# A change to a kernel

A Trainium2 kernel in raw Bass. Each change is traced through the code before it is run; then its result is given, and at the end why.

## The inputs

From the reference program:

~~~python
D_MODEL = 1024
BATCH = 1
SEQ = 1024
DEPTH = 1
D_HEAD = 64
N_HEADS_TOTAL = D_MODEL // D_HEAD
D_MIX = N_HEADS_TOTAL * D_HEAD
N_HEADS_DSA = N_HEADS_TOTAL // 2
N_HEADS_FOX = N_HEADS_TOTAL - N_HEADS_DSA
N_IDX_HEADS = 4
D_IDX = 64
TOP_K_MAX = 256
ROPE_THETA = 500000.0
ROT_DIM = D_HEAD // 4
ROT_DIM_IDX = D_IDX // 4
D_FF = ((8 * D_MODEL // 3 + 255) // 256) * 256
BLOCK_Q_FOX = 128
BLOCK_Q_DSA = 64
N_MOD = 6
RMS_EPS = 1e-6
SPLIT_SIZES = (
    N_HEADS_DSA * D_HEAD,
    N_HEADS_DSA * D_HEAD,
    N_HEADS_DSA * D_HEAD,
    N_IDX_HEADS * D_IDX,
    D_IDX,
    N_IDX_HEADS,
    N_HEADS_FOX * D_HEAD,
    N_HEADS_FOX * D_HEAD,
    N_HEADS_FOX * D_HEAD,
    N_HEADS_FOX,
)
D_IN = int(sum(SPLIT_SIZES))
SPLIT_POINTS = [int(v) for v in np.cumsum(SPLIT_SIZES)[:-1]]
kernel_name = "hymba_dsa_fox_adaln_block"
_drawn_inputs = setup_inputs
def setup_inputs(seed: int = 0) -> dict:
    key = jax.random.key(seed)
    ks = jax.random.split(key, 16)
    f32 = jnp.float32
    nrm = lambda k, shape, s: jax.random.normal(k, shape, f32) * s
    x = jax.random.normal(ks[0], (BATCH, SEQ, D_MODEL), f32)
    c = jax.random.normal(ks[1], (BATCH, D_MODEL), f32)
    offset = jax.random.randint(ks[2], (BATCH, 1), 0, 1024, dtype=jnp.int32)
    positions = (offset + jnp.arange(SEQ, dtype=jnp.int32)[None, :]).astype(jnp.int32)
    return {
        "x": x,
        "c": c,
        "positions": positions,
        "ada_w": nrm(ks[3], (DEPTH, D_MODEL, N_MOD * D_MODEL), 0.5 * D_MODEL ** -0.5),
        "ada_b": nrm(ks[4], (DEPTH, N_MOD * D_MODEL), 0.02),
        "norm_attn_g": 1.0 + nrm(ks[5], (DEPTH, D_MODEL), 0.02),
        "w_in": nrm(ks[6], (DEPTH, D_MODEL, D_IN), D_MODEL ** -0.5),
        "b_forget": 2.0 + nrm(ks[7], (DEPTH, N_HEADS_FOX), 0.5),
        "dsa_norm_g": 1.0 + nrm(ks[8], (DEPTH, N_HEADS_DSA * D_HEAD), 0.02),
        "fox_norm_g": 1.0 + nrm(ks[9], (DEPTH, N_HEADS_FOX * D_HEAD), 0.02),
        "w_out": nrm(ks[10], (DEPTH, D_MIX, D_MODEL), D_MIX ** -0.5),
        "norm_ffn_g": 1.0 + nrm(ks[11], (DEPTH, D_MODEL), 0.02),
        "w_gate": nrm(ks[12], (DEPTH, D_MODEL, D_FF), D_MODEL ** -0.5),
        "w_up": nrm(ks[13], (DEPTH, D_MODEL, D_FF), D_MODEL ** -0.5),
        "w_down": nrm(ks[14], (DEPTH, D_FF, D_MODEL), D_FF ** -0.5),
        "final_norm_g": 1.0 + nrm(ks[15], (D_MODEL,), 0.02),
    }
def setup_inputs(seed=0):
    import zlib
    import numpy as np
    out = dict(_drawn_inputs(seed))
    spreads = {}
    factors = {'norm_attn_g': 4.594,
     'dsa_norm_g': 8.0,
     'fox_norm_g': 8.0,
     'norm_ffn_g': 8.0,
     'final_norm_g': 2.867}
    for name, (base, spread) in spreads.items():
        noise = np.random.default_rng([zlib.crc32(name.encode()), seed]).standard_normal(out[name].shape)
        drawn = base * np.exp(spread * noise) if base else spread * noise
        out[name] = __import__('jax').numpy.asarray(drawn.astype(out[name].dtype))
    for name, factor in factors.items():
        out[name] = (out[name] * factor).astype(out[name].dtype)
    return out
~~~

## The kernel

This version passes the check below. Parts that the changes do not touch are left out, as marked.

~~~python
from contextlib import ExitStack
import numpy as np
import concourse.bass as bass
from concourse import mybir
F32 = mybir.dt.float32
F32R = mybir.dt.float32r
I32 = mybir.dt.int32
ALU = mybir.AluOpType
ACT = mybir.ActivationFunctionType
P = 128
SEQ = 1024
D = 1024
TT = SEQ // P
KT = D // P
DH = 64
NH = 8
# ... lines 17 to 25 left out
BANK = 512
# ... lines 27 to 41 left out
NC = len(CHUNK_COL)
PIECES = 4
N_PROJ = NC * PIECES
N_OUT = KT
FIRST_TOPK = TOPK // P
UNITS = 2 * NH * TT
def sel_off(t):
    return P * t * (t + 1) // 2
def proj_order():
    order = [("front",), ("angles",)] + [("tile", 0, t) for t in range(TT // 2 + 2, TT)]
    between = {(1, t): [("item", m) for m in items] for t, items in ((1, (0, 1)), (2, (2,)), (3, (3,)), (4, (4,)))}
    first_score = TT + 6
    scored = {divmod(first_score + at, TT): FIRST_TOPK + i for i, at in enumerate(SCORE_TILES)}
    between[(1, 5)] = [("gates",)]
    step, at = 0, first_score + COUNT_TILE
    between[divmod(at, TT)] = [("forget",)]
    while step < BISECT:
        here = between.setdefault(divmod(at, TT), [])
        for _ in range(1 + (at % 3 == 0)):
            if step < BISECT:
                here.append(("count", step))
                step += 1
        at += 1
    for ch in range(1, NC):
        for t in range(TT):
            if (ch, t) in scored:
                for half in range(2):
                    order += [("tile", ch, t, half), ("score", scored[ch, t], half)]
            else:
                order.append(("tile", ch, t))
            order += between.get((ch, t), [])
    return order
# ... lines 74 to 82 left out
CHOICE_LATE = {TT * hd + t: 1 for hd, tiles in enumerate(CHOICE_TILES) for t in tiles}
MOD_TILES = {hd: (6, 7) if hd < 6 else (1, 2, 6, 7) for hd in (*range(4, 12), 13)}
MOD_AT = [(hd, t) for hd, tiles in MOD_TILES.items() for t in tiles]
MOD_SLOT = [n % 2 if n < 4 else (n + 2) % 4 if n < 28 else 2 + n % 2 for n in range(4 * KT)]
MOD_PREV = [max((m for m in range(n) if MOD_SLOT[m] == MOD_SLOT[n]), default=None) for n in range(4 * KT)]
MOD_USES = [MOD_SLOT[:n + 1].count(MOD_SLOT[n]) for n in range(4 * KT)]
MOD_BASE = (0, 0, 2, 2)
V_PARTS = 2
# ... lines 91 to 102 stand in the diff
Y_GROUPS = [(k, half) for ks in (range(KT // 2, KT), range(KT // 2)) for half in range(2) for k in ks]
CHOICE_OPS = 8
CHOICE_EARLY = 5 * CHOICE_OPS
# ... lines 106 to 109 left out
VALUES = (3, 6)
QK_BASE = {1: 0, 2: 1, 4: 2, 5: 3}
# ... lines 112 to 121 left out
def products():
    order = []
    for i in range(PAIRS):
        if i == 0:
            for first, last in ((0, 2), (2, 4), (4, 5), (5, 6), (6, N_FORM)):
                for mat in range(2):
                    order += [(i, mat, f) for f in FORMS[first:last]]
        else:
            for mat in range(2):
                order += [(i, mat, f) for f in FORMS]
    return order
SEQ_FF = products()
AT_FF = {key: m for m, key in enumerate(SEQ_FF)}
SUMS = [m for m, key in enumerate(SEQ_FF) if LEFT[key[2]][1]]
# ... lines 136 to 151 left out
GA_BASE = 4 * [16] + 2 * [8 * (N_PROJ - PIECES)]
GB_BASE = 4 * [32] + 2 * [8 * KT]
GB_TARGET = []
for _m in range(N_DOWN):
    GB_TARGET.append((GB_TARGET[_m - DOWN_RAW_B] if _m >= DOWN_RAW_B else GB_BASE[_m]) + (32 if _m in DOWN_SUMS else 16))
GU_BASE = dict(zip(DOWN, 2 * [8 * (NC - 1) * TT] + [16 * MOD_SLOT.count(0), 16 * MOD_SLOT.count(1)] + 2 * [64 * V_PARTS] + [16]))
def done_first(t):
    return slice(BANK, D) if t < TT // 2 else slice(0, BANK)
def done_last(t):
    return slice(0, BANK) if t < TT // 2 else slice(BANK, D)
# ... lines 162 to 165 left out
def halves(n):
    return [(b, min(BANK, n - b)) for b in range(0, n, BANK)]
def transposes_plan():
    order = []
    for s in range(LAST_STEP):
        if s in ANGLE_UNITS:
            order.append(("C", ANGLE_UNITS.index(s)))
        if s in MOD_UNITS:
# ... lines 174 to 182 stand in the diff
def build(nc, x, c, positions, ada_w, ada_b, norm_attn_g, w_in, b_forget, dsa_norm_g, fox_norm_g,
          w_out, norm_ffn_g, w_gate, w_up, w_down, final_norm_g, out):
    x, c, positions, out = x[0], c[0], positions[0], out[0]
    ada_w, ada_b, w_in, w_out = ada_w[0], ada_b[0], w_in[0], w_out[0]
    w_gate, w_up, w_down = w_gate[0], w_up[0], w_down[0]
    qk_dram = nc.dram_tensor("qk_scratch", (len(TURNED), GW, SEQ), F32, kind="Internal").ap()
    v_dram = nc.dram_tensor("v_scratch", (len(VALUES), SEQ, GW), F32, kind="Internal").ap()
    cum_dram = nc.dram_tensor("cum_scratch", (2, NH, SEQ), F32, kind="Internal").ap()
    x1_dram = nc.dram_tensor("x1_scratch", (SEQ, D), F32, kind="Internal").ap()
    g2_dram = nc.dram_tensor("g2_scratch", (1, D), F32, kind="Internal").ap()
# ... lines 193 to 203 stand in the diff
        def alloc(stack, name, shape, dt=F32):
            return stack.enter_context(nc.sbuf_tensor(name, shape, dt))
        def at(kb, name, shape, dt=F32):
# ... lines 207 to 210 left out
        ident = alloc(ctx, "ident", [P, P])
# ... lines 212 to 215 left out
        gains = vecT[:, 3 * KT:6 * KT].rearrange("p (a k) -> p a k", a=3)
# ... lines 217 to 258 left out
        O = at(0, "O", [P, TT, D])
        g1b = at(32, "g1b", [P, D])
        QT = [at(kb, f"QT{i}", [P, SEQ], F32R) for i, kb in enumerate((180, 40, 52))]
        KA = [at(kb, f"KA{i}", [P, SEQ], F32R) for i, kb in enumerate((184, 44, 56))]
        KB = [at(kb, f"KB{i}", [P, SEQ], F32R) for i, kb in enumerate((188, 48, 60))]
# ... lines 264 to 286 left out
        wo_late = {3: at(120, "wolate3", [P, D]), 2: at(52, "wolate2", [P, D])}
        yh = at(40, "yh", [P, KT, SEQ], F32R)
        yl = at(72, "yl", [P, KT, SEQ], F32R)
# ... lines 290 to 314 left out
        PS = ctx.enter_context(nc.psum_tensor("PS", [P, 8, BANK], F32))
# ... lines 316 to 347 left out
        qkv_in = [sem(f"qkv_in{i}") for i in range(2)]
# ... lines 349 to 372 left out
        w_ready = sem("w_ready")
# ... lines 374 to 408 left out
        lg_done = sem("lg_done")
        ex_done = sem("ex_done")
        tp_pe = sem("tp_pe")
        tp_ev = sem("tp_ev")
# ... lines 413 to 418 stand in the diff
        md_ev = sem("md_ev")
        yroot = sem("yroot")
        yrstd = sem("yrstd")
        yn_ok = sem("yn_ok")
        yt_pe = sem("yt_pe")
        yt_hi = sem("yt_hi")
        yt_lo = sem("yt_lo")
# ... lines 426 to 450 left out
        gu_out = dict(zip(DOWN, (*stage_out, *mod_in[0:2], *qkv_in, cum_out)))
# ... lines 452 to 461 left out
        def low_done(engine, m):
            by_v = sum(e <= m for e in DOWN_BY_V)
# ... lines 464 to 478 left out
        for n in range(PIECES, N_PROJ):
# ... lines 480 to 486 left out
        def _(sp):
            def load_piece(n):
                ch, j = divmod(n, PIECES)
                if n >= PIECES + 2:
                    sp.wait_ge(w_ready, n - 1)
                w = IDXW if ch == 0 else GW
                held = raw0[:, n, 0:2 * w] if ch == 0 else raw[:, n % 2, 0:2 * w]
                done = raw0_in[n] if ch == 0 else raw_in[n % 2]
                dst = held.rearrange("p (a n) -> p a n", a=2)
                src = w_in[2 * j * P:(2 * j + 2) * P, :].rearrange("(a p) n -> p a n", p=P)
                w0 = IDXW - NH if ch == 0 else GW
                sp.dma_start(dst[:, :, 0:w0], src[:, :, CHUNK_COL[ch]:CHUNK_COL[ch] + w0]).then_inc(done, 16)
                if ch == 0:
                    sp.dma_start(dst[:, :, w0:w], src[:, :, COL_F:COL_F + NH]).then_inc(done, 16)
# ... lines 501 to 528 left out
            def load_values(p):
                cols = slice((p % 4) * 2 * DH, (p % 4 + 1) * 2 * DH)
                if p >= 2:
                    sp.wait_ge(pv_pe, N_GROUP * (p - 1))
                for part in range(V_PARTS):
                    tiles = slice(part * TT // V_PARTS, (part + 1) * TT // V_PARTS)
                    src = v_dram[p // 4].rearrange("(t p) n -> p t n", p=P)[:, tiles, cols]
                    sp.dma_start(Vn[p % 2][:, tiles, :], src).then_inc(qkv_in[p % 2], 16)
# ... lines 537 to 553 left out
            for ch in range(1, NC):
# ... lines 555 to 564 left out
                for t in range(TT):
                    q = TT * (ch - 1) + t
                    sp.wait_ge(pj_ev, TT * ch + t + 1)
                    if ch in TURNED:
                        f, half = divmod(t, 2)
                        dst = qk_dram[QK_BASE[ch], f * P:(f + 1) * P, half * BANK:(half + 1) * BANK]
                    else:
                        dst = v_dram[VALUES.index(ch), t * P:(t + 1) * P, :]
                    sp.dma_start(dst, stage[:, q % 2, :]).then_inc(stage_out[q % 2], 16)
# ... lines 574 to 590 left out
            def load_out(e):
                k = WO_ORDER[e]
                if k in wo_late:
                    sp.wait_ge(w_ready, N_PROJ + e - 1)
                    sp.wait_ge(qk_pe, (2 * NH - 1) * TT)
                    sp.dma_start(wo_late[k][:], w_out[k * P:(k + 1) * P, :]).then_inc(wo_in[e % 2], 16)
                    return
                if e >= 2:
                    sp.wait_ge(w_ready, N_PROJ + e - 1)
# ... lines 600 to 609 left out
            for hd in range(2 * NH - 2):
# ... lines 611 to 630 left out
                if hd == 3:
                    sp.wait_ge(md_ms, 2)
                    for i, dst in enumerate((g1b[0:1, :], mod23[0:1, 0, :], mod23[0:1, 1, :])):
                        sp.dma_start(dst, ada_b[(2 + i) * D:(3 + i) * D].rearrange("(a n) -> a n", a=1)
# ... lines 635 to 638 left out
                while n_mod < sum(h <= hd + 1 for h, _ in MOD_AT):
# ... lines 640 to 643 left out
            sp.wait_ge(pv_pe, N_PAIR * N_GROUP)
            def load_ff(i, mat, n):
                col = (2 * i + n) * P
                src = (w_gate, w_up)[mat][:, col:col + P].rearrange("(k p) n -> p k n", p=P)
# ... lines 648 to 654 stand in the diff
                    sp.wait_ge(yt_pe, 12 + t)
                sp.dma_start(O[:, t, :], x[t * P:(t + 1) * P, :]).then_inc(x_tile[t], 16)
            sp.wait_ge(g2_out, 16)
            load_ff(0, 1, 1)
            for t in range(TT):
                sp.wait_ge(x1_ok, 2 * t + 2)
                sp.dma_start(x1_dram[t * P:(t + 1) * P, :], O[:, t, :]).then_inc(x_tile[t], 16)
            sp.wait_ge(h2_pe, 2 * TT)
            load_ff(0, 1, 0)
            def load_down(m):
# ... lines 665 to 677 left out
                for e, part in enumerate(RIGHT[form][0:2]):
# ... lines 679 to 682 left out
            def store_sums(i):
                for e, f in enumerate(GU_ORDER):
                    sp.wait_ge(gs_ok, len(GU_ORDER) * i + e + 1)
                    sp.dma_start(gu_dram[int(f) - 1, i], GS[f][:]).then_inc(gu_out[f], 16)
            for i in range(PAIRS):
# ... lines 688 to 697 left out
                for f, (q, e) in GU_ALONE.items():
# ... lines 699 to 722 left out
        def _(pool):
            pool.memset(ident[:], 0.0).then_inc(const_st, 1)
# ... lines 725 to 729 left out
            pool.affine_select(out=ident[:], in_=ident[:], compare_op=ALU.not_equal, fill=1.0, base=0,
# ... lines 731 to 744 left out
            for n in range(N_PROJ):
# ... lines 746 to 757 left out
                held = raw0[:, n, 0:2 * w] if ch == 0 else raw[:, n % 2, 0:2 * w]
                split(n, hi[:, 0:2 * w], lo[:, 0:2 * w], held, rounded=ch == 0).then_inc(w_ready, 1)
            pool.wait_ge(pj_pe, (NC - 1) * TT)
            pool.wait_ge(w_ready, N_PROJ)
# ... lines 762 to 767 left out
            def prepare(hd):
# ... lines 769 to 777 left out
                low, rows = (CK[0:DH, b, :], slice(0, DH)) if hd < NH else (KB[i][:], slice(0, P))
                pool.tensor_tensor(low, Kd[rows, :], KA[i][rows, :].bitcast(F32), ALU.subtract).then_inc(k_lo, 1)
            def rotate(part):
# ... lines 781 to 787 stand in the diff
                    pool.wait_ge(rope_d, 2)
                    for i in range(2):
                        pool.tensor_tensor(RX[i][:], RX[i][:], cos[:], ALU.mult).then_inc(rope_d, 1)
# ... lines 791 to 794 left out
            def split_out(k):
# ... lines 796 to 806 left out
                else:
                    pool.wait_ge(pv_pe, N_PAIR * N_GROUP - (k == 3))
                src = wo_late[k][:] if k in wo_late else adar[:, e % 2, :]
                split(N_PROJ + e, wo[k][:, 0, :], wo[k][:, 1, :], src).then_inc(w_ready, 1)
# ... lines 811 to 814 left out
            for i, angle in enumerate((cosT, sinT)):
                pool.tensor_copy(spread[i][:], angle[:].unsqueeze(2).to_broadcast([P, TT, REPS, HALF])).then_inc(spread_ok, 1)
            for hd in range(2 * NH):
                if 1 <= hd and hd + 1 < 2 * NH:
                    prepare(hd + 1)
                    if hd + 1 in ROPE_HEADS:
                        rotate(ROPE_HEADS.index(hd + 1))
                    if hd == 3:
# ... lines 823 to 829 stand in the diff
                        split_out(k)
            for k in WO_ORDER[-len(wo_late):]:
                split_out(k)
# ... lines 833 to 893 left out
        def _(act):
# ... lines 895 to 900 left out
            def first_norm(half):
# ... lines 902 to 909 left out
                act.activation(stat[:, 1, cols], stat[:, 0, cols], ACT.Sqrt, bias=epsc[:], scale=1.0 / D).then_inc(root_ok, 1)
            def first_turned(half, first, stop):
                for k in range(first, stop):
# ... lines 913 to 917 left out
                    act.activation(hf1[:, g % 4, :], PS[:, 4 + g % 4, :], ACT.Identity, bias=shiftB[:, 0, k:k + 1],
                                   scale=scaleA[:, 0, k:k + 1]).then_inc(nt_act, 1)
                    if k % 2:
                        act.activation(hh[:, k, cols], PS[:, 4 + g % 4, :], ACT.Identity, bias=shiftB[:, 0, k:k + 1],
                                       scale=scaleA[:, 0, k:k + 1]).then_inc(nt_hi_a, 1)
            act.wait_ge(const_st, 5)
            def first_scaled(half):
                act.wait_ge(rstd_ok, half + 1)
                for t in range(half * TT // 2, (half + 1) * TT // 2):
                    act.activation(xs[:, t, :], xs[:, t, :], ACT.Identity, scale=rstd[:, 0, t:t + 1]).then_inc(xn_ok, 1)
# ... lines 928 to 952 left out
            def evac_item(m):
                for half in range(2):
# ... lines 955 to 957 left out
                    dst = kai[:, cols] if m == 0 else qti[:, m - 1, cols]
                    act.copy(dst, PS[:, 4 + g % 4, :]).then_inc(ix_ev, 1)
# ... lines 960 to 1011 left out
            def evac_group(g):
                n = group_no[g]
                act.wait_ge(tp_pe, n + 1)
                src = PS[:, 4 + n % 2, :]
                if g[0] == "C":
# ... lines 1017 to 1021 left out
                    act.copy(turnF[i][:, half * BANK:(half + 1) * BANK], src).then_inc(tp_ev, 1)
                elif g[0] == "M":
                    i = g[1]
                    if i < 4:
                        act.copy((g1b[:], mod23[:, 0, :])[i // 2][:, (i % 2) * BANK:(i % 2 + 1) * BANK], src).then_inc(tp_ev, 1)
                    else:
                        part = slice(4 * (i - 4), 4 * (i - 3))
                        act.copy(modc[:, part], src[:, 0:4]).then_inc(tp_ev, 1)
                else:
# ... lines 1031 to 1033 left out
                    first, w = halves(P * (t + 1))[b]
                    if hd % 2 == 0:
                        held = N_GROUP * (p - 1) + e + 1
                    else:
                        held = N_GROUP * p + e - 1 if e >= 2 else N_GROUP * (p - 1) + e + 3
                    if held > 0:
                        act.wait_ge(pv_pe, held)
                    j0, j1 = first // P, (first + w) // P
                    if hd % 2 == 0 and t == 1:
                        act.copy(pt_write(hd, t, 0, 1), src[:, 0:P])
                        act.copy(pt_write(hd, t, 1, 2), src[:, P:2 * P]).then_inc(tp_ev, 1)
                    elif j1 - j0 == 1:
                        act.copy(pt_write(hd, t, j0, j1), src[:, 0:w]).then_inc(tp_ev, 1)
                    else:
                        act.copy(pt_write(hd, t, j0, j1), src[:, 0:w].rearrange("p (j c) -> p j c", c=P)).then_inc(tp_ev, 1)
            def evac_output(p, half):
                act.wait_ge(pv_pe, N_GROUP * p + 2 * half + 2)
                act.copy(O[:, 4 * half:4 * half + 4, pair_cols(p)], PS[:, 6 + half, :].rearrange("p (t c) -> p t c", c=P)
                         ).then_inc(ot_ok, 1)
            def expo(u):
                n = P * (u % TT + 1)
                act.wait_ge(lg_done, u + 1)
                act.activation(LP[:, u % 3, 0:n], LP[:, u % 3, 0:n], ACT.Exp, bias=nmin[:, u:u + 1], scale=-1.0,
                               accum_out=sums[:, u:u + 1]).then_inc(ex_done, 1)
            def roots(kind):
# ... lines 1059 to 1064 stand in the diff
                    evac_group(("C", ANGLE_UNITS.index(s)))
                if s in MOD_UNITS:
# ... lines 1067 to 1087 stand in the diff
                    act.wait_ge(h2_pe, 2 * (t - 1))
                act.activation(xn2[:, t % 2, :], O[:, t, :], ACT.Square, accum_out=stat[:, 0, t:t + 1]).then_inc(h2_sq, 1)
                act.wait_ge(h2_sq, t + 1)
                act.activation(stat[:, 1, t:t + 1], stat[:, 0, t:t + 1], ACT.Sqrt, bias=epsc[:],
                               scale=1.0 / D).then_inc(h2_root, 1)
            def scale2(t):
# ... lines 1094 to 1098 left out
                for kh in range(2):
                    g = 2 * t + kh
                    act.wait_ge(h2_pe, g + 1)
                    for i in range(4):
                        k = 4 * kh + i
                        last = act.activation(F[half][:, k, tt * P:(tt + 1) * P], PS[:, 6 + g % 2, i * P:(i + 1) * P],
                                              ACT.Identity, bias=shiftB[:, 1, k:k + 1], scale=scaleA[:, 1, k:k + 1])
# ... lines 1106 to 1122 left out
            act.wait_ge(yt_lo, 2 * KT)
# ... lines 1124 to 1133 left out
            def copies(m):
                i, mat, form = SEQ_FF[m]
                C = (Cg, Cu)[mat]
                src = PS[:, m % N_SLOT, :]
                done = copied[mat]
# ... lines 1139 to 1157 left out
                if form == "2":
                    act.copy(C["21"][:], src).then_inc(done, 1)
                    act.mul(C["22"][:], src, -1.0).then_inc(done, 1)
                else:
                    act.copy(C["11" if form == "4" else "12"][:], src).then_inc(done, 1)
# ... lines 1163 to 1211 left out
            def last_root(t, bias):
                act.wait_ge(fin_sq, n_square[0])
                act.activation(stat[:, 1, t:t + 1], stat[:, 0, t:t + 1], ACT.Sqrt, bias=bias,
                               scale=1.0 / D).then_inc(fin_root, 1)
# ... lines 1216 to 1229 left out
            def last_scale(t):
# ... lines 1231 to 1233 left out
                act.activation(v, v, ACT.Identity, scale=rstd[:, 3, t:t + 1]).then_inc(fin_half, 1)
# ... lines 1235 to 1243 left out
        def _(dve):
# ... lines 1245 to 1287 left out
            dve.tensor_tensor(scaleA[:, 0, :], modT[:, KT:2 * KT], gains[:, 0, :], ALU.mult).then_inc(mod1_ok, 1)
# ... lines 1289 to 1318 left out
            for dst, a, b in ((tm[0], x1, co), (tm[1], x2, si), (tm[2], x2, co), (tm[3], x1, si)):
                dve.tensor_tensor(dst, a, b, ALU.mult).then_inc(ir_st, 1)
# ... lines 1321 to 1520 left out
            def biased(u):
                hd, t = divmod(u, TT)
                n = P * (t + 1)
                if u >= 3:
                    last = len(halves(P * ((u - 3) % TT + 1))) - 1
                    dve.wait_ge(tp_pe, group_no[("T", u - 3, last)] + 1)
                if hd < NH:
                    dve.wait_ge(strip_ok, 4)
                    bias = strip[:, SEQ - n:]
                else:
                    if t >= FIRST_TOPK:
                        dve.wait_ge(tk_done, t - FIRST_TOPK + 1)
                    bias = sel[:, sel_off(t):sel_off(t + 1)]
                dve.wait_ge(qk_pe, u + 1)
                b = 2 * (u % 2)
                v = PS[:, b:b + 2, :].rearrange("p a b -> p (a b)")[:, 0:n]
                dve.tensor_tensor_reduce(out=LP[:, u % 3, 0:n], in0=v, in1=bias, scale=1.0, scalar=3e38,
                                         op0=ALU.add, op1=ALU.min, accum_out=nmin[:, u:u + 1]).then_inc(lg_done, 1)
            sums_of = [g1b[:], mod23[:, 0, :], mod23[:, 1, :], mod23[:, 0, :]]
            def modulation(n):
# ... lines 1541 to 1545 left out
                dve.wait_ge(mod_in[MOD_SLOT[n]], MOD_BASE[MOD_SLOT[n]] + 16 * MOD_USES[n])
                if n >= 1:
                    dve.wait_ge(md_done, n)
# ... lines 1549 to 1562 stand in the diff
                if part != (1, 0) or t:
                    dve.wait_ge(ysum, n_sq[0])
                v = O[:, t, col:col + width]
                dve.tensor_tensor_reduce(out=junk[:, 0:width], in0=v, in1=v, scale=1.0, scalar=0.0, op0=ALU.mult,
# ... lines 1567 to 1570 left out
            def scaled(t, kind):
                v = O[:, t, kind * GW:(kind + 1) * GW]
                r = kind * TT + t
                dve.tensor_scalar(v, v, rstd[:, 1, r:r + 1], None, ALU.mult).then_inc(yn_ok, 1)
            LATE = 2 * DH
# ... lines 1576 to 1584 stand in the diff
                    square(t, GW, GW, (2, 1))
# ... lines 1586 to 1591 stand in the diff
                    dve.reciprocal(rstd[:, 1, TT:2 * TT], stat[:, 3, TT:2 * TT]).then_inc(yrstd, 1)
                    dve.wait_ge(yrstd, 1)
                if (hd, t) in MOD_AT:
                    modulation(MOD_AT.index((hd, t)))
                advance(CHOICE_LATE.get(s, 0))
            def y_low(g):
                k, half = Y_GROUPS[g]
                cols = slice(half * BANK, (half + 1) * BANK)
# ... lines 1600 to 1617 stand in the diff
            for g in range(KT // 2, KT // 2 + 2):
                y_low(g)
            dve.wait_ge(yroot, 2)
# ... lines 1621 to 1624 left out
            for g in range(KT // 2 + 2, KT):
                y_low(g)
            for t in range(TT // 2, TT):
                scaled(t, 0)
            for g in range(KT, 2 * KT):
                y_low(g)
            n_st = [0]
            def halves_of(t):
                half, tt = divmod(t, TT // 2)
                rows, cols = slice(t * P, (t + 1) * P), slice(tt * P, (tt + 1) * P)
                upper, lower = F[half][:, 0:KT // 2, cols], F[half][:, KT // 2:KT, cols]
                hi = [yh[:, 0:KT // 2, rows], yh[:, KT // 2:KT, rows]]
                lo = [yl[:, 0:KT // 2, rows], yl[:, KT // 2:KT, rows]]
# ... lines 1638 to 1653 left out
            def x_both(e, part):
                a, b = ((0, KT // 2), (0, 0), (KT // 2, KT // 2))[e]
                cols = slice(part * 2 * P, (part + 1) * 2 * P)
# ... lines 1657 to 1662 left out
            for s in range(TT + 1):
                if s < TT:
                    t = s
                    dve.wait_ge(x_tile[t], 32)
                    for nh in range(2):
                        q = 2 * t + nh
                        cols = slice(nh * BANK, (nh + 1) * BANK)
# ... lines 1670 to 1672 left out
                        dve.tensor_tensor(O[:, t, cols], PS[:, q % 4, :], O[:, t, cols], ALU.add).then_inc(x1_ok, 1)
# ... lines 1674 to 1680 left out
                    dve.tensor_scalar(xn2[:, t % 2, :], O[:, t, :], rstd[:, 2, t:t + 1], None, ALU.mult).then_inc(h2_xn, 1)
# ... lines 1682 to 1688 left out
            def combine(m):
                i, mat, form = SEQ_FF[m]
                C = (Cg, Cu)[mat]
                src = PS[:, m % N_SLOT, :]
                acted, done = copied[mat], combined[mat]
# ... lines 1694 to 1696 left out
                if form == "4":
                    dve.wait_ge(acted, 4 * i + 3)
                    dve.tensor_tensor(C["21"][:], src, C["21"][:], ALU.add).then_inc(done, 1)
                elif form == "3":
                    dve.wait_ge(acted, 4 * i + 4)
                    dve.tensor_tensor(C["22"][:], src, C["22"][:], ALU.add).then_inc(done, 1)
                elif form == "5":
                    dve.wait_ge(acted, 4 * i + 4)
                    dve.tensor_tensor(C["12"][:], src, C["12"][:], ALU.add).then_inc(done, 1)
                    dve.tensor_tensor(C["11"][:], C["11"][:], src, ALU.subtract).then_inc(done, 1)
                elif form == "1":
                    dve.wait_ge(done, 8 * i + 4)
                    dve.tensor_tensor(C["22"][:], src, C["22"][:], ALU.add).then_inc(done, 1)
                    dve.tensor_tensor(C["11"][:], src, C["11"][:], ALU.add).then_inc(done, 1)
                elif form == "6":
                    dve.wait_ge(done, 8 * i + 5)
                    dve.tensor_tensor(C["22"][:], src, C["22"][:], ALU.add).then_inc(done, 1)
                else:
                    dve.wait_ge(done, 8 * i + 6)
                    dve.tensor_tensor(C["11"][:], src, C["11"][:], ALU.add).then_inc(done, 1)
# ... lines 1717 to 1850 left out
        def _(pe):
# ... lines 1852 to 1869 left out
            pe.transpose(PS[:, 2, 0:6 * KT], vecs[:], ident[0:6 * KT, 0:6 * KT]).then_inc(vec_pe, 1)
# ... lines 1871 to 1877 left out
            def tile(ch, t, part=None, rows_of=None):
# ... lines 1879 to 1886 left out
                for k in rows_of:
# ... lines 1888 to 1890 left out
                    if t == 0 and k % 2 == 0:
                        pe.wait_ge(w_ready, n + 1)
# ... lines 1893 to 1901 left out
                    rows = slice(t * P, (t + 1) * P)
# ... lines 1903 to 1921 left out
            def item(m):
                for half in range(2):
# ... lines 1924 to 1928 left out
                    for i in range(4):
                        src = ixs[:, m % 2, 4 * half + i, :, :].rearrange("p a d -> p (a d)")
                        last = pe.transpose(PS[:, 4 + g % 4, i * P:(i + 1) * P], src, ident[:])
                    last.then_inc(ix_pe, 1)
            def index_scores(t, half):
                n = P * (t + 1)
                for h in range(half * IH // 2, (half + 1) * IH // 2):
# ... lines 1936 to 1942 left out
                    for b, w in halves(n):
                        dst = PS[:, 4 + 2 * (si % 2) + b // BANK, 0:w]
                        pe.matmul(dst, q, kai[:, b:b + w], start=True, stop=False)
                        last = pe.matmul(dst, q, kbi[:, b:b + w], start=False, stop=True)
                    last.then_inc(sc_pe, 1)
            def cumulative():
# ... lines 1949 to 1954 left out
                pe.transpose(PS[0:NH * TT, 5, 0:P], cumq[:], ident[:]).then_inc(cumT_pe, 1)
            for step in PROJ_ORDER:
# ... lines 1957 to 1966 left out
                elif step[0] == "angles":
                    pe.wait_ge(pos_row, 1)
                    pe.wait_ge(nt_act, 2 * KT)
                    pe.wait_ge(nt_hi_a, KT)
# ... lines 1971 to 1991 stand in the diff
                    if i < 4:
                        src = (g1b[:], mod23[:, 0, :])[i // 2][:, (i % 2) * BANK:(i % 2 + 1) * BANK]
                        pe.matmul(dst, ones[:], src, start=True, stop=True).then_inc(tp_pe, 1)
                        return
                    for j in range(4 * (i - 4), 4 * (i - 3)):
                        last = pe.matmul(dst[:, j % 4:j % 4 + 1], mod23[:, j // KT, (j % KT) * P:(j % KT + 1) * P], ones[:, 0:1],
                                         start=True, stop=True)
                    last.then_inc(tp_pe, 1)
                    return
                if g[0] == "C":
                    i, half = divmod(g[1], 2)
                    pe.wait_ge(spread_ok, SPREAD_OK + i + 1)
                    srcs = [spread[i][:, 4 * half + e, :, :].rearrange("p a d -> p (a d)") for e in range(4)]
                else:
                    u, b = g[1], g[2]
                    pe.wait_ge(ex_done, u + 1)
                    first, w = halves(P * (u % TT + 1))[b]
                    srcs = [LP[:, u % 3, first + i * P:first + (i + 1) * P] for i in range(w // P)]
                for i, src in enumerate(srcs):
                    last = pe.transpose(dst[:, i * P:(i + 1) * P], src, ident[:])
                last.then_inc(tp_pe, 1)
            def logits(u):
# ... lines 2014 to 2020 left out
                if u >= 2:
                    pe.wait_ge(lg_done, u - 1)
# ... lines 2023 to 2026 left out
                for b, w in halves(P * (t + 1)):
                    dst = PS[:, 2 * (u % 2) + b // BANK, 0:w]
                    pe.matmul(dst, q, KA[i][:, b:b + w], start=True, stop=False)
                    if hd < NH:
                        last = pe.matmul(dst, CQ[0:DH + 4, hd % 2, t * P:(t + 1) * P], CK[0:DH + 4, hd % 2, b:b + w],
                                         start=False, stop=True)
# ... lines 2033 to 2070 stand in the diff
                for k in ks:
                    if q == 0:
                        pe.wait_ge(w_ready, N_PROJ + WO_ORDER.index(k) + 1)
                    hi, lo = wo[k][:, 0, :], wo[k][:, 1, :]
                    done = three(PS[:, q % 4, :], (yh[:, k, rows], yl[:, k, rows]), (hi[:, cols], lo[:, cols]),
                                 first and k == ks[0], last and k == ks[-1])
                    if q == 2 * TT - 1 and k in WO_LAST:
# ... lines 2078 to 2084 stand in the diff
                        out_part(q, fox_rows, True, False)
# ... lines 2086 to 2099 stand in the diff
                    pe.wait_ge(yt_lo, 2 * KT)
                for kh in range(2):
                    g = 2 * t + kh
                    if g >= 2:
                        pe.wait_ge(h2_act, g - 1)
                    for i in range(4):
                        k = 4 * kh + i
                        last = pe.transpose(PS[:, 6 + g % 2, i * P:(i + 1) * P], xn2[:, t % 2, k * P:(k + 1) * P], ident[:])
                    last.then_inc(h2_pe, 1)
            for t in range(TT):
                pe.wait_ge(yt_lo, 2 * KT - (4 if t < 4 else 0))
# ... lines 2111 to 2114 left out
                for nh in range(2):
                    q = 2 * t + nh
                    if q < 4:
                        done = out_part(q, dsa_rows, False, True)
                    elif t == TT - 1:
                        done = out_part(q, range(len(WO_LAST), KT), False, True)
                    else:
                        pe.wait_ge(x1_ok, q - 3)
                        done = out_part(q, range(KT), True, True)
                    done.then_inc(op_pe, 1)
                if t >= 1:
                    turn2(t - 1)
            def right(form):
                first, second = slice(0, BANK), slice(BANK, SEQ)
                upper, lower = slice(0, KT // 2), slice(KT // 2, KT)
                if form in ("2", "4", "3", "5"):
                    cols = first if form in ("2", "4") else second
                    rows = upper if form in ("2", "3") else lower
                    return yh[:, rows, cols], yl[:, rows, cols]
# ... lines 2134 to 2142 left out
            for m, (i, mat, form) in enumerate(SEQ_FF):
# ... lines 2144 to 2157 left out
                if m == 4:
                    pe.wait_ge(h2_lo, 2 * (TT - 1))
                    for e in (4, 5):
                        pe.wait_ge(ws_ready, e + 1)
                        product(e, slice(0, BANK - P))
                    pe.wait_ge(h2_lo, 2 * TT)
                if m in (4, 5):
                    product(m, slice(BANK - P, BANK)).then_inc(pr_pe, 1)
# ... lines 2166 to 2170 left out
                product(m, slice(0, BANK)).then_inc(pr_pe, 1)
# ... lines 2172 to 2206 left out
def kernel(**inputs):
# ... lines 2208 to 2213 left out
    for name in _INS:
        a = _np.ascontiguousarray(inputs[name])
        arrays[f"in_{name}_dram"] = a
        args.append(nc.dram_tensor(f"in_{name}_dram", a.shape, _mybir.dt.from_np(a.dtype), kind="ExternalInput").ap())
    args.append(nc.dram_tensor("out_dram", (1, SEQ, D), _mybir.dt.float32, kind="ExternalOutput").ap())
# ... lines 2219 to 2221 left out
~~~

## The check

Each version is built for the chip and then run in the instruction-level simulator with its race detector on. The run must end, and the outputs must be finite and agree with the reference within bounds. A version can fail by a data race, a semaphore race, a deadlock, NaN or inf, wrong values, a read of memory that it has not written, or a refusal by the build. The simulator fills memory that was never written with NaN and refuses most reads of bytes that still belong to an earlier tile.

## Change 1, to the kernel above

~~~diff
--- before.py
+++ after.py
@@ -91,12 +91,13 @@
 PAIR = 2 * TT
 N_PAIR = NH
 N_GROUP = TT // 2
-VALUE_AT = {PAIR * p + at: (p, g) for p in range(N_PAIR) for g, at in enumerate((12, 14, 16, 18))}
-EVAC_AT = {PAIR * p + at: (p, half) for p in range(N_PAIR) for half, at in enumerate((15, 19))}
-BACK_AT = {PAIR * p + at: (p, half) for p in range(N_PAIR) for half, at in enumerate((16, 20))}
-NORM_AT = {PAIR * p + at: (p, half) for p in range(N_PAIR) for half, at in enumerate((17, 21))}
-LAST_STEP = PAIR * (N_PAIR - 1) + 21
-LAST_BACK = ("O", N_PAIR - 1, 1)
+PAIR_PRODUCTS = [(g, j) for g in range(N_GROUP) for j in range(2 * g + 2)]
+VALUE_PARTS = {(12, 2): 2, (14, 1): 1, (15, 2): 3, (17, 0): 2, (18, 0): 3, (22, 1): 5, (23, 2): 4}
+EVAC_AT = {PAIR * p + at: (p, half) for p in range(N_PAIR) for half, at in enumerate((17, 24))}
+BACK_AT = {PAIR * p + at: (p, half) for p in range(N_PAIR) for half, at in enumerate((20, 26))}
+NORM_AT = {PAIR * p + at: (p, half) for p in range(N_PAIR) for half, at in enumerate((23, 27))}
+LAST_STEP = PAIR * (N_PAIR - 1) + 28
+Y_EARLY = 2
 WO_ORDER = [0, 1, 4, 5, 6, 7, 3, 2]
 WO_HEAD = {0: 12, 1: 12, 4: 13, 5: 13, 6: 14, 7: 14}
 WO_LAST = (0, 1)
@@ -174,9 +175,16 @@
             order.append(("M", MOD_GROUP[MOD_UNITS.index(s)]))
         if 2 <= s < UNITS + 2:
             order += [("T", s - 2, b) for b in range(len(halves(P * ((s - 2) % TT + 1))))]
-        if s in BACK_AT:
-            order.append(("O", *BACK_AT[s]))
     return order
+def value_plan():
+    plan, done = {}, 0
+    for (at, place), n in sorted(VALUE_PARTS.items()):
+        for p in range(N_PAIR):
+            plan[PAIR * p + at, place] = (p, PAIR_PRODUCTS[done:done + n])
+        done += n
+    return plan
+def y_bank(g):
+    return g if g < Y_EARLY else 4 + (g - Y_EARLY) % 4
 def pair_cols(p):
     first = GW + p * 2 * DH if p < N_PAIR // 2 else (p - N_PAIR // 2) * 2 * DH
     return slice(first, first + 2 * DH)
@@ -193,11 +201,7 @@
     gu_dram = nc.dram_tensor("gu_scratch", (len(DOWN), PAIRS, P, BANK), F32, kind="Internal").ap()
     plan = transposes_plan()
     group_no = {g: n for n, g in enumerate(plan)}
-    ev_count = {g: sum(e[0] != "O" for e in plan[:n + 1]) for n, g in enumerate(plan)}
-    back_count = {g: sum(e[0] == "O" for e in plan[:n + 1]) for n, g in enumerate(plan)}
-    n_ev = sum(e[0] != "O" for e in plan)
-    def turn_bank(g):
-        return 6 if g == LAST_BACK else 4 + group_no[g] % 2
+    value_at = value_plan()
     with ExitStack() as ctx:
         def sem(name):
             return ctx.enter_context(nc.semaphore(name))
@@ -413,6 +417,7 @@
         pv_pe = sem("pv_pe")
         rv_ok = sem("rv_ok")
         ot_ok = sem("ot_ok")
+        back_pe = sem("back_pe")
         on_done = sem("on_done")
         wo_in = [sem(f"wo_in{i}") for i in range(2)]
         ysum = sem("ysum")
@@ -648,7 +653,7 @@
                 sp.dma_start(rawf[mat][n][:], src).then_inc(rawf_in[mat][n], 16)
             load_ff(0, 0, 1)
             load_ff(0, 0, 0)
-            sp.wait_ge(tp_ev, ev_count["M", 3])
+            sp.wait_ge(tp_ev, group_no["M", 3] + 1)
             sp.dma_start(g2_dram, mod23[0:1, 0, :]).then_inc(g2_out, 16)
             for t in range(TT):
                 if t % 4 == 0:
@@ -781,7 +786,7 @@
                 cos, sin = turnF
                 if part == 0:
                     pool.wait_ge(rx_in, RX_IN)
-                    pool.wait_ge(tp_ev, ev_count["C", 3])
+                    pool.wait_ge(tp_ev, group_no["C", 3] + 1)
                     for i in range(2):
                         pool.tensor_tensor(RT[i][:], RX[i][:], sin[:], ALU.mult).then_inc(rope_d, 1)
                 elif part == 1:
@@ -823,7 +828,7 @@
                         for dst in (g1b, mod23):
                             pool.memset(dst[:], 0.0).then_inc(md_ms, 1)
                     if hd == 9:
-                        pool.wait_ge(tp_ev, ev_count["M", 5])
+                        pool.wait_ge(tp_ev, group_no["M", 5] + 1)
                         pool.memset(mod23[:, 0, :], 0.0).then_inc(md_ms, 1)
                 for k in WO_ORDER:
                     if WO_HEAD.get(k) == hd:
@@ -1059,6 +1064,11 @@
                 act.wait_ge(ysum, TT if kind else 3 * TT + 1)
                 act.activation(stat[:, 3, kind * TT:(kind + 1) * TT], stat[:, 2, kind * TT:(kind + 1) * TT], ACT.Sqrt,
                                bias=epsc[:], scale=1.0 / GW).then_inc(yroot, 1)
+            def y_high(g):
+                k, half = Y_GROUPS[g]
+                cols = slice(half * BANK, (half + 1) * BANK)
+                act.wait_ge(yt_pe, g + 1)
+                act.activation(yh[:, k, cols], PS[:, y_bank(g), :], ACT.Identity, scale=gains[:, 1, k:k + 1]).then_inc(yt_hi, 1)
             for s in range(LAST_STEP):
                 hd, t = divmod(s, TT)
                 if s in ANGLE_UNITS:
@@ -1067,21 +1077,22 @@
                     evac_group(("M", MOD_GROUP[MOD_UNITS.index(s)]))
                 if s == 13 * TT + 2:
                     roots(1)
+                if s in EVAC_AT:
+                    evac_output(*EVAC_AT[s])
                 if 2 <= s < UNITS + 2:
                     for b in range(len(halves(P * ((s - 2) % TT + 1)))):
                         evac_group(("T", s - 2, b))
-                if s in EVAC_AT:
-                    evac_output(*EVAC_AT[s])
+                if s == UNITS + 1:
+                    act.wait_ge(w_ready, N_PROJ + N_OUT - len(wo_late))
+                    for g in range(Y_EARLY):
+                        y_high(g)
                 if s < UNITS:
                     expo(s)
-            act.wait_ge(w_ready, N_PROJ + N_OUT - len(wo_late))
-            for g, (k, half) in enumerate(Y_GROUPS):
+            for g in range(Y_EARLY, 2 * KT):
                 if g == KT:
                     roots(0)
                     act.wait_ge(w_ready, N_PROJ + N_OUT)
-                cols = slice(half * BANK, (half + 1) * BANK)
-                act.wait_ge(yt_pe, g + 1)
-                act.activation(yh[:, k, cols], PS[:, 4 + g % 4, :], ACT.Identity, scale=gains[:, 1, k:k + 1]).then_inc(yt_hi, 1)
+                y_high(g)
             def root2(t):
                 act.wait_ge(x1_ok, 2 * t + 2)
                 if t >= 2:
@@ -1549,14 +1560,13 @@
                 dve.scalar_tensor_tensor(out=sums_of[i], in0=mod_weights(n), scalar=cact[:, k:k + 1], in1=sums_of[i],
                                          op0=ALU.mult, op1=ALU.add).then_inc(md_done, 1)
             def normalise(p, half):
-                g = ("O", p, half)
                 tiles = slice(4 * half, 4 * half + 4)
-                dve.wait_ge(tp_pe, group_no[g] + 1)
+                dve.wait_ge(back_pe, 2 * p + half + 1)
                 r, of = (v[:, PAIR * p:PAIR * (p + 1)].rearrange("p (a t) -> p a t", a=2)[:, :, tiles] for v in (rinv, sums))
                 dve.reciprocal(r, of).then_inc(rv_ok, 1)
-                dve.wait_ge(rv_ok, back_count[g])
+                dve.wait_ge(rv_ok, 2 * p + half + 1)
                 dve.tensor_tensor(O[:, tiles, pair_cols(p)].rearrange("p t (a d) -> p t a d", a=2),
-                                  PS[:, turn_bank(g), :].rearrange("p (t a d) -> p t a d", t=4, a=2),
+                                  PS[:, 6 + half, :].rearrange("p (t a d) -> p t a d", t=4, a=2),
                                   r.rearrange("p a t -> p t a").unsqueeze(3).to_broadcast([P, 4, 2, DH]), ALU.mult
                                   ).then_inc(on_done, 1)
             def square(t, col, width, part):
@@ -1576,9 +1586,9 @@
             dve.wait_ge(pj_pe, NC * TT)
             for s in range(UNITS):
                 hd, t = divmod(s, TT)
-                biased(s)
                 if s in NORM_AT:
                     normalise(*NORM_AT[s])
+                biased(s)
                 if t == 4 and hd + 1 < 2 * NH:
                     query_lo(hd + 1)
                 if hd == 12:
@@ -1586,6 +1596,7 @@
                 if hd == 14:
                     scaled(t, 1)
                 if hd == 15:
+                    dve.wait_ge(on_done, 2 * (N_PAIR - 1) - 1 + t // N_GROUP)
                     square(t, 0, GW - LATE, (2, 0))
                 if hd == 13 and t == 5:
                     dve.wait_ge(yroot, 1)
@@ -1600,18 +1611,20 @@
                 dve.wait_ge(yt_hi, g + 1)
                 if k == 3:
                     dve.wait_ge(g2_out, 16)
-                dve.scalar_tensor_tensor(out=yl[:, k, cols], in0=PS[:, 4 + g % 4, :], scalar=gains[:, 1, k:k + 1],
+                dve.scalar_tensor_tensor(out=yl[:, k, cols], in0=PS[:, y_bank(g), :], scalar=gains[:, 1, k:k + 1],
                                          in1=yh[:, k, cols].bitcast(F32), op0=ALU.mult, op1=ALU.subtract).then_inc(yt_lo, 1)
             normalise(N_PAIR - 1, 0)
+            for g in range(Y_EARLY):
+                y_low(g)
             normalise(N_PAIR - 1, 1)
-            for g in range(KT // 2):
+            for g in range(Y_EARLY, KT // 2):
                 y_low(g)
             dve.wait_ge(on_done, 2 * N_PAIR)
             for t in range(TT):
                 square(t, GW - LATE, LATE, (4, 0))
             dve.wait_ge(ysum, n_sq[0])
             dve.tensor_tensor(stat[:, 2, 0:TT], stat[:, 2, 0:TT], stat[:, 4, 0:TT], ALU.add).then_inc(ysum, 1)
-            dve.wait_ge(tp_ev, ev_count["M", 3])
+            dve.wait_ge(tp_ev, group_no["M", 3] + 1)
             dve.tensor_copy(shiftB[:, 1, :], modc[:, 0:KT]).then_inc(md_ev, 1)
             dve.scalar_tensor_tensor(out=scaleA[:, 1, :], in0=modc[:, KT:2 * KT], scalar=1.0, in1=gains[:, 2, :],
                                      op0=ALU.add, op1=ALU.mult).then_inc(md_ev, 1)
@@ -1971,21 +1984,9 @@
                     pe.transpose(PS[:, 7, 0:TT], posr[:], ident[0:TT, 0:TT]).then_inc(pos_pe, 1)
             def turn(g):
                 n = group_no[g]
-                held = ("O", N_PAIR - 1, 0) if g == LAST_BACK else plan[n - 2] if n >= 2 else None
-                if g == LAST_BACK:
-                    pe.wait_ge(ot_ok, 2 * N_PAIR - 1)
-                elif held and held[0] == "O":
-                    pe.wait_ge(on_done, back_count[held])
-                elif held:
-                    pe.wait_ge(tp_ev, ev_count[held])
-                dst = PS[:, turn_bank(g), :]
-                if g[0] == "O":
-                    p, half = g[1], g[2]
-                    pe.wait_ge(ot_ok, 2 * p + half + 1)
-                    for i in range(4):
-                        last = pe.transpose(dst[:, i * P:(i + 1) * P], O[:, 4 * half + (i ^ 1), pair_cols(p)], ident[:])
-                    last.then_inc(tp_pe, 1)
-                    return
+                if n >= 2:
+                    pe.wait_ge(tp_ev, n - 1)
+                dst = PS[:, 4 + n % 2, :]
                 if g[0] == "M":
                     i = g[1]
                     pe.wait_ge(md_done, MOD_NEEDS[i])
@@ -2033,38 +2034,64 @@
                     else:
                         last = pe.matmul(dst, q, KB[i][:, b:b + w], start=False, stop=True)
                 last.then_inc(qk_pe, 1)
-            def values(p, g):
-                t = 2 * g + 1
-                pe.wait_ge(tp_ev, ev_count["T", PAIR * p + TT + t, len(halves(P * (t + 1))) - 1])
-                if g == 0:
-                    pe.wait_ge(qkv_in[p % 2], 16 * V_PARTS * (p // 2 + 1))
-                if p >= 1 and g % 2 == 0:
-                    pe.wait_ge(ot_ok, 2 * p - 1 + g // 2)
-                for j in range(t + 1):
+            def turn_back(p, half):
+                pe.wait_ge(ot_ok, 2 * p + half + 1)
+                for i in range(4):
+                    last = pe.transpose(PS[:, 6 + half, i * P:(i + 1) * P], O[:, 4 * half + (i ^ 1), pair_cols(p)], ident[:])
+                last.then_inc(back_pe, 1)
+            def values(s, place):
+                p, products = value_at.get((s, place), (0, []))
+                for g, j in products:
+                    t = 2 * g + 1
+                    if j == 0:
+                        pe.wait_ge(tp_ev, group_no["T", PAIR * p + TT + t, len(halves(P * (t + 1))) - 1] + 1)
+                        if g == 0:
+                            pe.wait_ge(qkv_in[p % 2], 16 * V_PARTS * (p // 2 + 1))
+                        if p >= 1 and g % 2 == 0:
+                            pe.wait_ge(on_done, 2 * p - 1 + g // 2)
                     n = 2 * P if j < t else P
                     for a in range(2):
                         rows = slice(a * DH, (a + 1) * DH)
                         last = pe.matmul(PS[rows, 6 + g // 2, (g % 2) * 2 * P:(g % 2) * 2 * P + n], Vn[p % 2][:, j, rows],
                                          pt_read(2 * p + a, g, j), start=j == 0, stop=j == t)
-                last.then_inc(pv_pe, 1)
+                    if j == t:
+                        last.then_inc(pv_pe, 1)
+            def turn_y(g):
+                k, half = Y_GROUPS[g]
+                pe.wait_ge(yn_ok, TT if k >= KT // 2 else TT + 4 * (half + 1))
+                if g < Y_EARLY:
+                    pe.wait_ge(lg_done, UNITS - 1)
+                elif g < Y_EARLY + 2:
+                    pe.wait_ge(tp_ev, len(plan))
+                elif g < Y_EARLY + 4:
+                    pe.wait_ge(on_done, 2 * N_PAIR)
+                else:
+                    pe.wait_ge(yt_lo, g - 3)
+                for i in range(4):
+                    last = pe.transpose(PS[:, y_bank(g), i * P:(i + 1) * P], O[:, 4 * half + i, k * P:(k + 1) * P], ident[:])
+                last.then_inc(yt_pe, 1)
             pe.wait_ge(cumT_ok, 2)
             pe.wait_ge(sign_cnt, len(SIGN_TILES) * BISECT)
             for s in range(LAST_STEP):
                 if s < UNITS:
                     logits(s)
+                values(s, 0)
                 if s in ANGLE_UNITS:
                     turn(("C", ANGLE_UNITS.index(s)))
                 if s in MOD_UNITS:
                     turn(("M", MOD_GROUP[MOD_UNITS.index(s)]))
-                if 2 <= s < UNITS + 2:
-                    for b in range(len(halves(P * ((s - 2) % TT + 1)))):
-                        turn(("T", s - 2, b))
+                n_turn = len(halves(P * ((s - 2) % TT + 1))) if 2 <= s < UNITS + 2 else 0
+                if n_turn:
+                    turn(("T", s - 2, 0))
+                values(s, 1)
+                if n_turn == 2:
+                    turn(("T", s - 2, 1))
+                if s == UNITS:
+                    for g in range(Y_EARLY):
+                        turn_y(g)
                 if s in BACK_AT:
-                    turn(("O", *BACK_AT[s]))
-                if s in VALUE_AT:
-                    values(*VALUE_AT[s])
-            pe.wait_ge(tp_ev, n_ev)
-            pe.wait_ge(on_done, 2 * N_PAIR - 1)
+                    turn_back(*BACK_AT[s])
+                values(s, 2)
             def out_part(q, ks, first, last):
                 rows = slice(q // 2 * P, (q // 2 + 1) * P)
                 cols = slice(q % 2 * BANK, (q % 2 + 1) * BANK)
@@ -2078,7 +2105,7 @@
                         done.then_inc(wo_part, 1)
                 return done
             dsa_rows, fox_rows = range(KT // 2), range(KT // 2, KT)
-            for g, (k, half) in enumerate(Y_GROUPS):
+            for g in range(Y_EARLY, 2 * KT):
                 if g == KT:
                     pe.wait_ge(yt_lo, KT // 2)
                     for q in range(2):
@@ -2086,14 +2113,7 @@
                 if g == KT + KT // 2:
                     for q in range(2, 4):
                         out_part(q, fox_rows, True, False)
-                pe.wait_ge(yn_ok, TT if k >= KT // 2 else TT + 4 * (half + 1))
-                if g == 2:
-                    pe.wait_ge(on_done, 2 * N_PAIR)
-                if g >= 4:
-                    pe.wait_ge(yt_lo, g - 3)
-                for i in range(4):
-                    last = pe.transpose(PS[:, 4 + g % 4, i * P:(i + 1) * P], O[:, 4 * half + i, k * P:(k + 1) * P], ident[:])
-                last.then_inc(yt_pe, 1)
+                turn_y(g)
             def turn2(t):
                 pe.wait_ge(h2_xn, t + 1)
                 if t == 0:
~~~

### Trace

1. The hunks in order.
 - Constants: `VALUE_PARTS` splits the value products over steps. `EVAC_AT`, `BACK_AT` and `NORM_AT` move to 17/24, 20/26 and 23/27, `LAST_STEP` becomes 140, and `Y_EARLY` = 2 is new.
 - Plan: "O" entries leave `transposes_plan`; `value_plan` and `y_bank` are new.
 - `ev_count`, `back_count`, `n_ev` and `turn_bank` go, and `value_at` comes.
 - Semaphore `back_pe` is new. The SP, Pool and DVE waits on `tp_ev` become `group_no[...] + 1`.
 - ACT: `y_high` is new, `evac_output` stands before the T evacuations, and two early y groups run at step 129.
 - DVE: `normalise` reads bank 6 + half, precedes `biased`, and an `on_done` wait precedes `square` in head 15. `y_low` uses `y_bank`, with two groups between the last normalisations.
 - PE: `turn` loses its O branch. `turn_back`, the split `values`, and `turn_y` are new, and the Y loop starts at 2.

2. Do the parts cover all products? Group sizes are 2, 4, 6 and 8, so 20. The parts sorted by (at, place) are 2+1+3+2+3+5+4 = 20. So g0 is done at 12, g1 runs at 14 and ends at 15, and g2 takes j0-1 at 17, j2-4 at 18 and j5 at 22. Then g3 takes j0-3 at 22 and j4-7 at 23. `pv_pe` rises only at `j == t`, in group order, so its final value is still 32.

3. Are the inputs there? T of unit u is turned at step u+2. g0 needs pair offset 9, turned at 11; g1 needs 11, turned at 13; g2 needs 13, turned at 15; g3 needs 15, turned at 17. Each is earlier than its first product. Both tp semaphores now count only planned groups, so `group_no + 1` is the exact count. `turn` waits `tp_ev, n - 1`, which means group n-2 is evacuated, and that group had the same bank, 4 + n%2.

4. Can the postponed groups deadlock ACT? For an odd head, `held` with e >= 2 is 4p+e-1. At offset 14 this needs g0 (done at 12), at 16 it needs g1 (done at 15). For an even head of the next pair, e=2 comes at offset 22 and needs 4p+3. PE there issues turn b0, then `values(s, 1)`, which finishes g2 before turn b1. ACT may stall on b0, but PE needs only older evacuations to reach g2's end, and g3's own wait is for a group evacuated at 17. At offset 24, e=3 needs g3, done at 23. No cycle. The line that defines e is left out; t//2 is what the formulas imply.

5. PSUM banks 6 and 7. g0 and g1 fill bank 6 by 15. ACT reads it at 17 after `pv_pe` 4p+2. `turn_back` waits `ot_ok` 2p+1 and overwrites it at 20. DVE waits `back_pe` 2p+1 at 23. The next pair's g0 waits `on_done, 2 * p - 1`, which for pair 1 is 1, exactly `normalise(0,0)`. Bank 7: g2 of pair 1 waits 2, `normalise(0,1)`. While ACT or DVE reads bank 6, PE is writing bank 7, so no collision arises. Each group's accumulation is uninterrupted within its bank: g1 starts after g0 ends, hence a cleared bit range does not cut an open sum.

6. DVE order. `normalise(p,0)` before `biased(23)` needs PE step 20, whose logits wait for `biased(18)`. `normalise(p,1)` before `biased(27)` needs PE step 26, whose logits need `biased(24)`. Its T of unit 24 needs `expo(24)`, hence `biased(24)` too. Both precede. ACT step 24 waits PE step 23, which wants evacuations of step 22. It clears.

7. Squares in head 15. Pair 6 normalises at 119 and 123, giving `on_done` 13 and 14. The new wait asks 13 + t//4 at steps 120 to 127: 13 for t=0..3 over tiles 0-3, and 14 from t=4 (step 124). The columns are 0:384, pairs 4 to 6. This same-engine read after write is therefore covered by a semaphore.

8. The tail. For s=128 PE finishes T of 126, then `turn_y(0)` and `turn_y(1)` write banks 0 and 1. Unit 126 used banks 0-1 and 127 uses 2-3. `lg_done` >= 127 means `biased(126)` has read its banks, and 127 is elsewhere. `yn_ok` >= 8 comes from head 14. ACT at 129 evacuates output (7,0), whose groups ended at 127, then T of 127, then runs `y_high(0..1)`. DVE takes `normalise(7,0)` (`back_pe` 15, PE step 132), y_low 0 and 1, then `normalise(7,1)` (PE step 138, after ACT step 136). No engine waits on a later item of another.

9. Later Y groups. Banks for g=2,3 are 4,5, guarded by `tp_ev, len(plan)`. g=4,5 use 6,7, guarded by `on_done` 16. g=6 reuses bank 4 of g=2 and waits `yt_lo` 3. At g=15 it waits 12, covering g=11, whose bank is 5, as is g=15's. `out_part` into banks 0-1 follows `yt_lo` 4, so the early y data has been read. ACT reads before DVE through `yt_hi`, also on banks 0 and 1.

10. Do the early SBUF writes hit live data? `yh` for k=4,5 begins at 56 and 60 KB, over `KA[2]` and `KB[2]`. Slot 2 would be head 14's if slots go by head mod 3. PE's matmuls for it precede `turn_y(0)` and complete in order, and `yt_pe` proves that. `yl` for k=4,5 lies at 88 and 92 KB, first halves only. Its older occupants are left out. LP reads would be finished, since ACT has evacuated the last T before `yt_hi` rises. A P-transpose or `Vn` buffer there would still be read by g2/g3 of pair 7, and the printed lines cannot settle that.

11. Does SP stall longer? `load_values(p)` waits for pair p-2, now finished at step 16p-9 instead of 16p-14. The loop to `2 * NH - 2` points to loading head hd+2. At iteration 2p-1 it blocks modulation of head 2p and loads for head 2p+2, both later than 16p-9. The order inside lines 611 to 630 is left out.

12. New semaphore `back_pe`: one producer, PE, rising by one in the order of pairs and halves, with thresholds matched exactly. Whether the total fits cannot be counted. The new operands keep the old kinds: PE writes PSUM, ACT and DVE read one PSUM tensor each.

13. Weighing: every printed wait matches its producer. The riskiest new access is the early `yh`/`yl` writing before pair 7's values finish. On the PSUM side `pe.wait_ge(lg_done, UNITS - 1)` closes it, and on the `yh` side `yt_pe` does, while `yl`'s former occupants stay unseen. The forecast is a pass.

Verdict before the run: it passes the check (chance of passing: 79 in 100).

### Result

The version passed the check. It also gave the right result on a Trainium2 chip.

## Why change 1 passed

A near version failed with a data race:

~~~text
RaceCondition: Single-core race (core 0)
READ(O) without proper synchronization with prior op WRITE(O) which is DVE instruction #811, but this READ is only synchronized with DVE instructions through #810.
Prior Instruction I-7026 : DVE TensorTensor wait:S[rv_ok]>=13 out=[dt.float32@O_set+256:[[8192, 128], [1024, 4], [1, 128]]] in=[dt.float32@PS_set+3072:[[4096, 128], [1, 512]], dt.float32@rinv_set+96:[[128, 128], [1, 4], [8, 2], [0, 64]]] op=AluOpType.mult  update:S[on_done]++1
[cut]
~~~

From that version to this one:

~~~diff
--- before.py
+++ after.py
@@ -1597,4 +1597,5 @@
                     scaled(t, 1)
                 if hd == 15:
+                    dve.wait_ge(on_done, 2 * (N_PAIR - 1) - 1 + t // N_GROUP)
                     square(t, 0, GW - LATE, (2, 0))
                 if hd == 13 and t == 5:
~~~

The place most easily broken is head 15's `square(t, 0, GW - LATE, (2, 0))`. It reads `O` columns 0:384, and pair 6 normalises 256:384 only at step 119 for tiles 0 to 3 and step 123 for tiles 4 to 7, just before their squares at steps 120 to 123 and 124 to 127.

The deciding rule is the message's demand that a DVE read of another DVE instruction's output be synchronised. The Trainium skill says likewise that the DRAIN does not make a same-engine read-after-write safe.

The near version lacks `dve.wait_ge(on_done, 2 * (N_PAIR - 1) - 1 + t // N_GROUP)`. Its message names a write waiting for `rv_ok` >= 13 at `O_set+256`, which is `normalise(6, 0)`. The reader is not printed, but the one line that differs stands before head 15's `square` and the version with it passes, so the reader is one of those squares, most likely the one at t = 0, covered only through #810. The added wait asks for 13 at t = 0 to 3 and 14 from t = 4, one count for each half.

Before the change pair 6 normalised at steps 113 and 117. PE's `turn` then ran `pe.wait_ge(on_done, back_count[held])` two groups after each of pair 6's O groups. Later `logits` and `qk_pe` carried that order back to DVE before the squares. Change 1 removes that wait. Of the PE waits on `on_done` that remain, the first to cover pair 6, in `values` for pair 7, comes at step 124 and asks only for 13, and the one for 14 comes at step 129, after the squares. They cover neither the early squares nor the second half.

The trace in hindsight. The forecast was right. Step 7 decided it: it placed the writes at 119 and 123, the squares at 120 to 127, and matched 13 and 14 to the tile halves. Step 4 took the meaning of e from left-out code, step 10 left the older occupants of `yl` open, step 11 did not see the order of SP's loads, and step 12 could not count the semaphores. The simulator's pass settles these doubts for this check: no race, stale read, deadlock or refusal came of them. The final step ranked the early `yh`/`yl` writes as riskiest, while the near version broke at the place step 7 had closed.

To carry over. When a change moves a DVE write later or removes a cross-engine wait that came after it, look for later DVE reads of those bytes, and check that a semaphore count covers each part read.
